# A change to a kernel

A Trainium2 kernel in raw Bass. Each change is traced through the code before it is run; then its result is given, and at the end why.

## The inputs

From the reference program:

~~~python
D_MODEL = 1024
BATCH = 1
SEQ = 256
DEPTH = 1
PLE_DIM = 256
GLA_HEADS = 4
GLA_DK = D_MODEL // 8
GLA_DV = D_MODEL // 4
GLA_GATE_RANK = 16
GLA_GATE_TAU = 16.0
GLA_CHUNK = 64
MOBA_HEADS = 8
MOBA_DH = D_MODEL // 8
MOBA_BLOCK = 256
MOBA_TOPK = 3
MOBA_QCHUNK = 32
D_FF = 4 * D_MODEL
EPS = 1e-6
IN_SPLITS = (
    GLA_HEADS * GLA_DK,
    GLA_HEADS * GLA_DK,
    GLA_HEADS * GLA_DV,
    GLA_GATE_RANK,
    GLA_HEADS * GLA_DV,
    MOBA_HEADS * MOBA_DH,
    MOBA_HEADS * MOBA_DH,
    MOBA_HEADS * MOBA_DH,
    D_MODEL,
    D_MODEL,
)
N_IN = sum(IN_SPLITS)
DEPTH_2 = 2
CHUNK = 64
N_MIXERS = 3
ALPHA = (2.0 * DEPTH_2) ** 0.25
BETA = (8.0 * DEPTH_2) ** -0.25
LN_EPS = 1e-5
RMS_EPS = 1e-6
SC_WIDTH = 3
MLA_HEADS = 8
QK_NOPE = 128
QK_ROPE = 64
V_HEAD = 128
Q_LORA = 3 * D_MODEL // 8
KV_LORA = D_MODEL // 4
ROPE_THETA = 10000.0
Q_BLOCK = 128
CONF_WIDTH = 31
D_FF_2 = 4 * D_MODEL
N_A = len(range(0, DEPTH_2, N_MIXERS))
N_B = len(range(1, DEPTH_2, N_MIXERS))
def setup_inputs(seed=0):
    out = dict(first_inputs(seed))
    for name, value in second_inputs(seed + 1).items():
        if name != "x":
            out[name + "_2"] = value
    return out
def setup_inputs(seed=0):
    import zlib
    import numpy as np
    out = dict(_drawn_inputs(seed))
    spreads = {}
    factors = {'gla_gate_w2': 2.744,
     'gla_gate_b': 6.634,
     'gla_out_norm': 5.575,
     'moba_q_norm': 8.0,
     'moba_k_norm': 8.0,
     'norm_ple': 8.0,
     'mla_g_q_2': 8.0,
     'mla_w_uq_2': 2.669,
     'mla_g_kv_2': 8.0,
     'mla_w_uk_2': 2.983}
    for name, (base, spread) in spreads.items():
        noise = np.random.default_rng([zlib.crc32(name.encode()), seed]).standard_normal(out[name].shape)
        drawn = base * np.exp(spread * noise) if base else spread * noise
        out[name] = __import__('jax').numpy.asarray(drawn.astype(out[name].dtype))
    for name, factor in factors.items():
        out[name] = (out[name] * factor).astype(out[name].dtype)
    return out
~~~

## The kernel

This version passes the check below. Parts that the changes do not touch are left out, as marked.

~~~python
import concourse.bass as bass
from concourse import mybir
from contextlib import ExitStack
SEQ, D, D_FF = 256, 1024, 4096
T = SEQ // 128
KD = D // 128
GLA_H, GLA_DK, GLA_DV, GLA_RANK, GLA_CHUNK = 4, 128, 256, 16, 64
HEADS, DH = 8, 128
PLE = 256
QL, KVL, NOPE, ROPE = 384, 256, 128, 64
CONV = 3
EPS, LN_EPS = 1e-6, 1e-5
# ... lines 13 to 16 left out
UNIT, SLOTS = 2048, 4
N_MIX = 44
N_FF = 32
# ... lines 20 to 24 left out
U_MLA = U_FF1 + N_FF
U_WO = U_MLA + 10
# ... lines 27 to 29 left out
C_COS, C_SIN, C_GM = 1152, 1216, 1280
N_CONST = 1408
V_CONV, V_GLA, V_QN, V_KN, V_GQ, V_GKV, N_VEC = 0, 24, 32, 33, 34, 37, 39
def program(nc, a, out):
# ... lines 34 to 36 left out
    def rows4(w, k0, c0, width, nk=4):
        return w[k0:k0 + nk * 128, c0:c0 + width].rearrange("(k p) c -> p k c", p=128)
# ... lines 39 to 56 left out
    units += [rows4(a["w_ple"][0], 0, 0, 1024, nk=2)] + four(a["w_ple_gate"][0])
# ... lines 58 to 62 left out
    units += [rows4(a["mla_w_dkv_2"][0], 512 * k, 0, KVL + ROPE) for k in range(2)]
    units += [rows4(a["mla_w_dq_2"][0], 512 * k, 0, QL) for k in range(2)]
    units += [a[n][0].rearrange("(k p) h d -> p k (h d)", p=128) for n in ("mla_w_uk_2", "mla_w_uv_2")]
    units += [rows4(a["mla_w_uq_2"][0], 0, 384 * q, 384, nk=3) for q in range(4)]
# ... lines 67 to 70 left out
    with ctx:
        def sb(name, cols, dt=f32, rows=128):
            return ctx.enter_context(nc.sbuf_tensor(name, [rows] + list(cols), dt))
        def sem(name):
            return ctx.enter_context(nc.semaphore(name))
# ... lines 76 to 78 left out
        X = sb("X", [T, D])
        XT_h = sb("XT_h", [KD, SEQ], f32r)
        XT_l = sb("XT_l", [KD, SEQ], f32r)
# ... lines 82 to 87 left out
        CST = sb("CST", [N_CONST])
        COLS = sb("COLS", [N_VEC + 1])
        ST = sb("ST", [160])
        R = sb("R", [11264])
# ... lines 92 to 96 left out
        ACC = ctx.enter_context(nc.psum_tensor("ACC", [128, 4, 512], f32))
# ... lines 98 to 113 left out
        COS = cut(CST, C_COS, T, 32)
        SIN = cut(CST, C_SIN, T, 32)
        GLA_MASK = cut(CST, C_GM, T, 64).bitcast(i32)
        vec = lambda i: COLS[:, i:i + 1]
        GQ, LA, GK, GV = cut(R, 0, T, 512), cut(R, 1024, T, 512), cut(R, 2048, T, 512), cut(R, 3072, T, 2, 512)
        GR, MQ = cut(R, 5120, T, 2, 512), cut(R, 0, T, 2, 512)
        GV, GR, MQ = (v.rearrange("p t b c -> p b t c") for v in (GV, GR, MQ))
# ... lines 121 to 126 left out
        SG0, Y0, Y1, SG1 = cut(R, 9216, T, 512), cut(R, 10240, T, 512), cut(R, 0, T, 512), cut(R, 1024, T, 512)
# ... lines 128 to 134 left out
        RELU, SQ, XN = cut(R, 0, 2, 512), cut(R, 1024, 2, 512), cut(R, 2048, T, D)
# ... lines 136 to 141 left out
        QPT, QPK = cut(R, 6144, 4, SEQ), cut(R, 7168, T, HEADS * ROPE)
        KPT, KPK = R[:, 8192:8448], cut(R, 8448, T, 2 * ROPE)
        CQ, CKV = cut(R, 8704, T, QL), cut(R, 9472, T, KVL)
# ... lines 145 to 162 left out
        rstd_ready, xn_ready = sem("rstd_ready"), sem("xn_ready")
        xt_psum, xt_hi, xt_lo = sem("xt_psum"), sem("xt_hi"), sem("xt_lo")
        x_ready, mv_ready = sem("x_ready"), sem("mv_ready")
# ... lines 166 to 176 left out
        sig_e, gr_ready = sem("sig_e"), sem("gr_ready")
# ... lines 178 to 184 left out
        ple_sb, pg_sig = sem("ple_sb"), sem("pg_sig")
# ... lines 186 to 191 left out
        def block_read(b):
            if b in (4, 5):
                return gr_ready, b - 3
            if b in (13, 15):
                return y_ready, (b - 11) // 2
            if b >= 12:
                return sig_e, {12: 3, 14: 4, 16: 5, 17: 6}[b]
# ... lines 199 to 205 left out
        def _(sp):
            def load(n, slot, view):
                nk, width = view.shape[1], view.shape[2]
                dst = RAW[:, slot, 0:nk * width].rearrange("p (k c) -> p k c", c=width)
                sp.dma_start(dst, view).then_inc(raw_ready[slot], 16)
            sp.dma_start(IDENT, a["consts"][:, C_ID:C_ID + 128]).then_inc(ident_loaded, 16)
            for t in range(T):
                sp.dma_start(X[:, t, :], a["x"][0, 128 * t:128 * t + 128, :]).then_inc(x_loaded[t], 16)
            sp.dma_start(LR_RAW, w_in[:, O_LR:O_LR + GLA_RANK].rearrange("(k p) c -> p k c", p=128)).then_inc(lr_loaded, 16)
            for n in range(N_UNITS):
# ... lines 216 to 222 left out
                if n + 1 in (U_FF0, U_FF1, U_FF2):
                    base, up, down = ffs[(U_FF0, U_FF1, U_FF2).index(n + 1)]
# ... lines 225 to 235 left out
            for t in range(T):
                sp.wait_ge(x_ready, 12 + t + 1)
                sp.dma_start(out[0, 128 * t:128 * t + 128, :], X[:, t, :]).then_inc(stored, 16)
            sp.wait_ge(stored, 16 * T)
        @block.gpsimd
        def _(pool):
# ... lines 242 to 262 left out
            def att_norm(j):
                p, PROB = j % 2, PROBS[j // HEADS]
                pool.wait_ge(rinv_ready, j + 1)
                pool.tensor_scalar(PROB[:, p, 0:128], PROB[:, p, 0:128], RINV[:, p, 0:1], None, ALU.mult).then_inc(sc_norm, 1)
                pool.tensor_scalar(PROB[:, p, 128:384], PROB[:, p, 128:384], RINV[:, p, 1:2], None,
                                   ALU.mult).then_inc(sc_norm, 1)
# ... lines 269 to 272 left out
            pool.wait_ge(xt_lo, 4)
            pool.memset(ZERO, 0.0).then_inc(const_set, 1)
            pool.wait_ge(xn_ready, 4)
            gain(GAIN, a["norm_ple"][0])
            for j, (g, b) in enumerate((("ln_mix_g_2", "ln_mix_b_2"), ("ln_ff_g_2", "ln_ff_b_2")) * 2):
                if j == 0:
                    pool.wait_ge(xn_ready, 6)
                else:
                    pool.wait_ge(x_ready, 6 + 2 * j)
# ... lines 282 to 289 left out
        def _(act):
            own = [0]
            def chain(ins):
                own[0] += 1
                ins.then_inc(act_self, 1)
                act.wait_ge(act_self, own[0])
            def hi(n, slot, turn, width=UNIT, old=True):
# ... lines 297 to 299 left out
                act.activation(HI[:, slot, 0:width], RAW[:, slot, 0:width], ACT.Copy).then_inc(hi_ready, 1)
            def hi_at(n):
                if n < N_UNITS:
                    w = UNIT if units[n] is None else UNIT_K[n] * UNIT_C[n]
                    hi(n, n % SLOTS, 16 * (n // SLOTS + 1), w, n >= SLOTS)
            def rstd(dst, src, scale, eps):
                chain(act.activation(dst, src, ACT.Ln, bias=eps, scale=scale))
                return act.activation(dst, dst, ACT.Exp, scale=-0.5)
            def xt_split(e, t):
                act.wait_ge(xt_psum, 2 * e + t + 1)
                act.activation(XT_h[:, :, 128 * t:128 * t + 128],
                               C[:, 2 * t:2 * t + 2, :].rearrange("p b (k s) -> p (b k) s", s=128), ACT.Copy).then_inc(xt_hi, 1)
            def rms(r, tiles=range(T)):
                for t in tiles:
# ... lines 314 to 316 left out
                    else:
                        act.wait_ge(x_ready, 2 * (r - 1) + t + 1)
                    junk = XN0 if r == 0 else XN
                    chain(act.activation(junk[:, t, :], X[:, t, :], ACT.Square, accum_out=SS[:, t:t + 1]))
                    rstd(RSTD[:, t:t + 1], SS[:, t:t + 1], 1.0 / D, EPSC).then_inc(rstd_ready, 1)
            def ln(j, tiles=range(T)):
                for t in tiles:
                    act.wait_ge(mv_ready, 2 * j + t + 1)
                    rstd(RSTD[:, t:t + 1], MVAR[:, t, 1:2], 1.0, LNEPSC).then_inc(rstd_ready, 1)
            def att_exp(j):
                p, PROB = j % 2, PROBS[j // HEADS]
                act.wait_ge(sc_max, j + 1)
                act.activation(PROB[:, p, 0:128], PROB[:, p, 0:128], ACT.Exp, bias=NMAX[:, p, 0:1],
                               accum_out=RSUM[:, p, 0:1])
                act.activation(PROB[:, p, 128:384], PROB[:, p, 128:384], ACT.Exp, bias=NMAX[:, p, 1:2],
# ... lines 332 to 340 left out
            def feed_forward(f, base):
# ... lines 342 to 351 left out
                for half in range(2):
                    squares(0, half, base + half)
                    square(0, half)
                    hi_at(base + half + SLOTS)
                def step(i, i_unit, par, peel):
                    for q in range(4):
# ... lines 358 to 360 left out
                        if peel:
                            hi_at(base + 2 + 4 * i + q + SLOTS)
# ... lines 363 to 370 left out
            hi_at(0)
# ... lines 372 to 375 left out
            for n in range(1, SLOTS):
                hi_at(n)
# ... lines 378 to 388 left out
            sig_of = {4: GR[:, 0], 5: GR[:, 1], 12: SG0, 14: SG0, 16: SG1, 17: SG0}
# ... lines 390 to 396 left out
                rstd(RQ[:, r], SSQ[:, r], 1.0 / DH, EPSC).then_inc(m_rstd, 1)
            for u in range(N_MIX):
                b = u // 2
                if u % 2 and b < 18:
                    src = ACC[:, 2 * (b % 2):2 * (b % 2) + 2, :]
                    if b in sig_of:
# ... lines 403 to 409 stand in the diff
                            act.wait_ge(kd_ready, 2)
                        if b == 10:
                            act.wait_ge(g2_psum, GLA_H)
                        act.activation(blocks[b], src, ACT.Copy).then_inc(blk_sb, 1)
                if u == 0:
                    setup_rest()
                if u == 1:
                    act.wait_ge(z_psum, 1)
                    zz = C[:, 0:2, :]
                    chain(act.activation(LA, zz, ACT.Abs))
                    chain(act.activation(LA, LA, ACT.Exp, scale=-1.0))
                    act.activation(LA, LA, ACT.Ln, bias=ONEC, scale=1.0).then_inc(z_l, 1)
                if u == 3:
                    act.wait_ge(cum_psum, 1)
                    cb = C[:, 0:2, :].rearrange("p b (h s) -> p (b h) s", s=SEQ)
                    act.activation(QD, cb, ACT.Exp)
                    act.activation(KDT, cb, ACT.Exp, scale=-1.0)
                    act.activation(LA, C[:, 2:4, :], ACT.Exp).then_inc(cum_exp, 1)
                for h in range(GLA_H):
# ... lines 429 to 431 left out
                    if u == 11 + 2 * h:
# ... lines 433 to 436 left out
                        chain(r)
                        rstd(GSS, GSS, 1.0 / GLA_DV, EPSC).then_inc(g2_rstd, 1)
                    if u == 12 + 2 * h:
                        act.wait_ge(g3_psum, h + 1)
                        for j in range(2):
                            act.activation(HT_h[:, 2 * h + j, :], C[:, 3, 256 * j:256 * j + 256], ACT.Copy,
                                           scale=vec(V_GLA + 2 * h + j)).then_inc(g3_hi, 1)
# ... lines 444 to 446 left out
                if 0 <= h < HEADS:
                    act.wait_ge(m2_psum, h + 1)
                    act.activation(QKT[:, h % 2, 0:256], C[:, 0, 0:256], ACT.Copy, scale=vec(V_QN)).then_inc(m2_q, 1)
# ... lines 450 to 455 left out
                if u in (38, 40):
                    k = 2 * (u - 38)
                    act.wait_ge(xt_psum, 3 + (u - 38) // 2)
                    act.activation(XT_h[:, k:k + 4, :], C[:, k // 2:k // 2 + 2, :].rearrange("p b (k s) -> p (b k) s", s=SEQ),
                                   ACT.Copy).then_inc(xt_hi, 1)
                if u < N_MIX - 2:
                    hi_at(u + SLOTS)
            def finish_pair(last, e, scales=None):
                for t in range(T):
                    if scales is not None:
                        scales[0](scales[1], (t,))
                    xt_split(e, t)
                hi_at(last - 1 + SLOTS)
                hi_at(last + SLOTS)
            finish_pair(U_FF0 - 1, 2, (rms, 1))
            feed_forward(0, U_FF0)
            rms(2)
            for t in range(T):
                act.wait_ge(tail, 3) if t == 0 else act.wait_ge(unit_used, U_PLE + 1)
                act.activation(PLEO[:, t, :], C[:, 2 * t:2 * t + 2, :].rearrange("p b c -> p (b c)"), ACT.Copy).then_inc(ple_sb, 1)
            finish_pair(U_PLE - 1, 3)
            for q in range(3):
                hi_at(U_PLE + q + SLOTS)
            for t in range(T):
                act.wait_ge(tail, 4) if t == 0 else act.wait_ge(unit_used, U_CONV)
                act.activation(SG[:, t, :], ACC[:, 2 * t:2 * t + 2, :].rearrange("p b c -> p (b c)"),
                               ACT.Sigmoid).then_inc(pg_sig, 1)
            finish_pair(U_CONV - 1, 4)
            for q in range(12):
# ... lines 485 to 490 left out
                hi_at(n + SLOTS)
# ... lines 492 to 495 left out
            for q in range(2):
                hi_at(U_CONVO + q + SLOTS)
            finish_pair(U_FF1 - 1, 5, (ln, 0))
            feed_forward(1, U_FF1)
            finish_pair(U_MLA - 1, 6, (ln, 1))
            def latent(i, junk, bank, width, last):
                act.wait_ge(unit_used, last + 1)
                for t in range(T):
                    r = act.activation(junk[:, t, :], ACC[:, bank + t, 0:width], ACT.Square,
                                       accum_out=GSS[:, t:t + 1])
                chain(r)
                rstd(RQ[:, 2 * i:2 * i + 2], GSS, 1.0 / width, EPSC).then_inc(l_rstd, 1)
                act.wait_ge(l_rstd, i + 1)
            def latent_high(ks, psum, bank0):
                act.wait_ge(l_psum, psum)
# ... lines 511 to 523 stand in the diff
            act.wait_ge(unit_used, U_MLA + 5)
            act.activation(KNT, ACC[:].rearrange("p b (h s) -> p (b h) s", s=SEQ), ACT.Copy).then_inc(kn_sb, 1)
            hi_at(U_MLA + 4 + SLOTS)
            act.wait_ge(unit_used, U_MLA + 6)
            act.activation(VT, C[:].rearrange("p (t b) c -> p t (b c)", t=T), ACT.Copy).then_inc(v_sb, 1)
            hi_at(U_MLA + 5 + SLOTS)
            scale = float(NOPE + ROPE) ** -0.5
            for s in range(4 + HEADS + 2):
                if s < 4:
                    n = U_MLA + 6 + s
                    act.wait_ge(unit_used, n + 1)
                    act.activation(QNT[:, 2 * s:2 * s + 2, :].rearrange("p a b -> p (a b)"), ACC[:, 2 * (s % 2), :],
                                   ACT.Copy, scale=scale).then_inc(uq_nope, 1)
                if 1 <= s < 5:
                    act.wait_ge(qp_psum, s)
                    act.activation(QPT[:, s - 1, :], C[:, 0, 0:256], ACT.Copy, scale=scale).then_inc(qp_sb, 1)
# ... lines 540 to 545 left out
                if s < 4:
                    hi_at(n + SLOTS)
                if s in (8, 9):
                    hi_at(U_WO + s - 8 + SLOTS)
# ... lines 550 to 553 left out
        def _(dve):
            own = [0]
            def chain(ins):
                own[0] += 1
                ins.then_inc(dve_self, 1)
                dve.wait_ge(dve_self, own[0])
            def low(n, slot, width=UNIT):
                dve.wait_ge(hi_ready, n + 1)
                dve.tensor_tensor(LO[:, slot, 0:width], RAW[:, slot, 0:width], HI[:, slot, 0:width].bitcast(f32),
                                  ALU.subtract).then_inc(lo_ready, 1)
            def low_at(n):
                if n < N_UNITS:
                    low(n, n % SLOTS, UNIT if units[n] is None else UNIT_K[n] * UNIT_C[n])
            def xt_low(e, t):
                dve.wait_ge(xt_hi, 2 * e + t + 1)
                s = slice(128 * t, 128 * t + 128)
                dve.tensor_tensor(XT_l[:, :, s], C[:, 2 * t:2 * t + 2, :].rearrange("p b (k s) -> p (b k) s", s=128),
                                  XT_h[:, :, s].bitcast(f32), ALU.subtract).then_inc(xt_lo, 1)
            gains = [0]
            def rms_apply(r, e=None):
                gains[0] += 1
                dve.wait_ge(gain_loaded, 16 * gains[0])
                dst, g = (XN0, GAIN0) if r == 0 else (XN, GAIN)
                for t in range(T):
                    dve.wait_ge(rstd_ready, 2 * r + t + 1)
                    dve.scalar_tensor_tensor(dst[:, t, :], X[:, t, :], RSTD[:, t:t + 1], g, ALU.mult,
                                             ALU.mult).then_inc(xn_ready, 1)
                    if e is not None:
                        xt_low(e, t)
            def finish_pair(last, e):
                for t in range(T):
                    xt_low(e, t)
                low_at(last - 1 + SLOTS)
                low_at(last + SLOTS)
            def add_to_x(pair, last_unit):
                for t in range(T):
                    dve.wait_ge(tail, pair) if t == 0 else dve.wait_ge(unit_used, last_unit + 1)
                    dve.tensor_tensor(X[:, t, :], X[:, t, :], ACC[:, 2 * t:2 * t + 2, :].rearrange("p b c -> p (b c)"),
                                      ALU.add).then_inc(x_ready, 1)
            def layer_norm(j, pair, last_unit, e=None):
                gains[0] += 2
                for t in range(T):
                    x = X[:, t, :]
                    dve.wait_ge(tail, pair) if t == 0 else dve.wait_ge(unit_used, last_unit + 1)
                    if t == 1 and e is not None:
                        xt_low(e, 0)
                    chain(dve.scalar_tensor_tensor(x, x, ALPHA, ACC[:, 2 * t:2 * t + 2, :].rearrange("p b c -> p (b c)"),
                                                   ALU.mult, ALU.add))
                    dve.bn_stats(BN[:, t, 0:6], X[:, t, 0:512])
                    chain(dve.bn_stats(BN[:, t, 6:12], X[:, t, 512:1024]))
# ... lines 604 to 606 left out
                    chain(dve.scalar_tensor_tensor(x, x, MVAR[:, t, 0:1], GAIN, ALU.subtract, ALU.mult))
                    dve.wait_ge(rstd_ready, 6 + 2 * j + t + 1)
                    dve.scalar_tensor_tensor(x, x, RSTD[:, t:t + 1], BIAS, ALU.mult, ALU.add).then_inc(x_ready, 1)
                if e is not None:
                    xt_low(e, 1)
                    low_at(last_unit - 1 + SLOTS)
                    low_at(last_unit + SLOTS)
            def att_scores(j, table, slope):
# ... lines 615 to 618 left out
                chain(dve.scalar_tensor_tensor(PROB[:, p, :], table, slope, C[:, 1, 0:384], ALU.mult, ALU.add))
                dve.tensor_reduce(NMAX[:, p, 0:1], PROB[:, p, 0:128], AX.X, ALU.max, negate=True)
                dve.tensor_reduce(NMAX[:, p, 1:2], PROB[:, p, 128:384], AX.X, ALU.max, negate=True).then_inc(sc_max, 1)
            def att_inverse(j):
# ... lines 623 to 626 left out
                dve.reciprocal(RINV[:, p, :], RSUM[:, p, :]).then_inc(rinv_ready, 1)
# ... lines 628 to 631 left out
            def feed_forward(f, base):
                def square(c, par, half):
                    k = 4 * par + 2 * half
                    dve.wait_ge(ff_relu, c * 2 + (16 * f + half + 1))
                    dve.tensor_tensor(SQ[:, half, :], RELU[:, half, :], RELU[:, half, :], ALU.mult).then_inc(ff_sq, 1)
# ... lines 637 to 641 left out
                for half in range(2):
                    square(0, 0, half)
                    low_at(base + half + SLOTS)
# ... lines 645 to 651 left out
                for q in range(4):
                    if q < 2:
                        square(7, 1, q)
                    low_at(base + 26 + q + SLOTS)
            rms_apply(0)
            low_at(0)
            for t in range(T):
                xt_low(0, t)
            dve.wait_ge(lr_split, 1)
# ... lines 661 to 668 stand in the diff
                dve.wait_ge(m_sq, i + 1)
                dve.tensor_reduce(SSQ[:, r], MSQ.rearrange("p t (h d) -> p t h d", d=DH), AX.X, ALU.add).then_inc(m_ssq, 1)
                dve.wait_ge(m_rstd, i + 1)
# ... lines 672 to 692 stand in the diff
                    k = 2 * (u - 38)
                    dve.wait_ge(xt_hi, 3 + (u - 38) // 2)
                    dve.tensor_tensor(XT_l[:, k:k + 4, :], C[:, k // 2:k // 2 + 2, :].rearrange("p b (k s) -> p (b k) s", s=SEQ),
                                      XT_h[:, k:k + 4, :].bitcast(f32), ALU.subtract).then_inc(xt_lo, 1)
                if u == 0:
                    dve.wait_ge(p_hi, 1)
                    dve.tensor_tensor(PT_l[:].rearrange("p a b -> p (a b)"), C[:, 3, :],
# ... lines 700 to 703 left out
                if u == 4:
                    dve.wait_ge(cum_exp, 1)
                    dec = QD.rearrange("p h (n c) -> p h n c", c=GLA_CHUNK)[:, :, :, GLA_CHUNK - 1]
                    chain(dve.tensor_copy(DEC, dec))
                    dve.wait_ge(qt_psum, 1)
                    dve.scalar_tensor_tensor(QD, C[:, 2:4, :].rearrange("p b (h s) -> p (b h) s", s=SEQ),
                                             float(GLA_DK) ** -0.5, QD, ALU.mult, ALU.mult).then_inc(qd_ready, 1)
                if u == 5:
                    dve.wait_ge(kt_psum, 1)
                    dve.tensor_tensor(KDT, C[:, 0:2, :].rearrange("p b (h s) -> p (b h) s", s=SEQ), KDT,
                                      ALU.mult).then_inc(kd_ready, 1)
                    dve.tensor_tensor(GK, GK, LA, ALU.mult).then_inc(kd_ready, 1)
                for h in range(GLA_H):
                    if u == 10 + 2 * h:
# ... lines 718 to 725 left out
                        for n in (1, 2):
                            r = dve.scalar_tensor_tensor(S[:, n, :], S[:, n - 1, :], DEC[:, h, n:n + 1],
                                                         KV_of(n), ALU.mult, ALU.add)
                            if n == 1:
                                chain(r)
                        r.then_inc(g1_ready, 1)
                    if u == 11 + 2 * h:
                        dve.wait_ge(g2_rstd, h + 1)
                        dve.wait_ge(gr_ready, 1 + h // 2)
                        if h >= 1:
                            dve.wait_ge(g3_psum, h)
                        for t in range(T):
                            r = dve.scalar_tensor_tensor(OTOK[:, t, :], C[:, 2, 256 * t:256 * t + 256], GSS[:, t:t + 1],
                                                         GRt[:, t, GLA_DV * h:GLA_DV * h + GLA_DV], ALU.mult, ALU.mult)
                        r.then_inc(g2_ready, 1)
                    if u == 12 + 2 * h:
                        for j in range(2):
                            dve.wait_ge(g3_hi, 2 * h + 2)
                            dve.scalar_tensor_tensor(HT_l[:, 2 * h + j, :], C[:, 3, 256 * j:256 * j + 256],
                                                     vec(V_GLA + 2 * h + j), HT_h[:, 2 * h + j, :].bitcast(f32),
                                                     ALU.mult, ALU.subtract).then_inc(g3_lo, 1)
# ... lines 747 to 749 left out
                if 0 <= h < HEADS:
                    dve.wait_ge(m2_q, h + 1)
                    dve.tensor_scalar(QKT[:, h % 2, 256:512], C[:, 0, 256:512], vec(V_KN), float(DH) ** -0.5,
                                      ALU.mult, ALU.mult).then_inc(m2_k, 1)
                if 1 <= h < HEADS + 1:
                    att_scores(h - 1, DIST, 2.0 ** (-h))
                if 3 <= h < HEADS + 3:
                    att_low(h - 3)
                if u < N_MIX - 2:
# ... lines 759 to 766 stand in the diff
                low_at(U_FF0 - 2 + half + SLOTS)
            feed_forward(0, U_FF0)
            add_to_x(2, U_PLE - 1)
            rms_apply(2)
            finish_pair(U_PLE - 1, 3)
            for q in range(3):
                low_at(U_PLE + q + SLOTS)
            for t in range(T):
                dve.wait_ge(pg_sig, t + 1)
                s = SG[:, t, :]
                dve.wait_ge(ple_sb, 2)
                chain(dve.tensor_tensor(s, s, PLEO[:, t, :], ALU.mult))
                dve.tensor_tensor(X[:, t, :], X[:, t, :], s, ALU.add).then_inc(x_ready, 1)
            finish_pair(U_CONV - 1, 4)
            chain(dve.memset(Z[:, :, 0:2], 0.0))
            for q in range(12):
# ... lines 783 to 785 left out
                if part == 1:
                    dve.wait_ge(cv_c, pair + 1)
                    dve.tensor_tensor(Z[:, :, 2:258], bank, CS[:, pair % 2, :].rearrange("p (a s) -> p a s", a=2),
                                      ALU.mult).then_inc(cv_z, 1)
# ... lines 790 to 792 left out
                    for tap in (2, 1, 0):
                        for j in range(2):
                            w = vec(V_CONV + 8 * tap + 2 * pair + j)
                            z = Z[:, j, tap:tap + 256]
                            if tap == 2:
                                r = dve.tensor_scalar(VB[:, j, :], z, w, None, ALU.mult)
                            else:
                                r = dve.scalar_tensor_tensor(VB[:, j, :], z, w, VB[:, j, :], ALU.mult, ALU.add)
                        chain(r)
                low_at(n + SLOTS)
                if part == 2:
                    dve.tensor_tensor(VB, VB, bank, ALU.mult).then_inc(cv_v, 1)
# ... lines 805 to 808 left out
            for q in range(2):
                low_at(U_CONVO + q + SLOTS)
            layer_norm(0, 5, U_FF1 - 1, 5)
            feed_forward(1, U_FF1)
            layer_norm(1, 6, U_MLA - 1, 6)
            def latent(i, dst, bank, width):
                dve.wait_ge(l_rstd, i + 1)
                for t in range(T):
                    dve.tensor_scalar(dst[:, t, :], ACC[:, bank + t, 0:width], RQ[:, 2 * i + t:2 * i + t + 1], None,
                                      ALU.mult).then_inc(l_norm, 1)
            def latent_low(ks, high, low_bank):
                for i, k in enumerate(ks):
                    dve.wait_ge(l_hi, high[i])
                    dve.scalar_tensor_tensor(HT_l[:, k, :], C[:, low_bank + i // 2, 256 * (i % 2):256 * (i % 2) + 256],
                                             vec(LATENT_GAIN[k]), HT_h[:, k, :].bitcast(f32), ALU.mult,
                                             ALU.subtract).then_inc(l_lo, 1)
            def rope(dst, x1, x2, cos, sin):
                shape = list(x1.shape)
                n = shape[1] * shape[2] * (shape[3] if len(shape) == 4 else 1)
                tmp = [RT[:, i, 0:n] for i in range(2)]
                if len(shape) == 4:
                    tmp = [v.rearrange("p (t h c) -> p t h c", h=shape[2], c=32) for v in tmp]
                    cos, sin = (v.unsqueeze(2).broadcast_to(shape) for v in (cos, sin))
                else:
                    tmp = [v.rearrange("p (t c) -> p t c", c=32) for v in tmp]
                for d, f1, f2, op in ((dst[0], cos, sin, ALU.subtract), (dst[1], sin, cos, ALU.add)):
                    dve.tensor_tensor(tmp[0], x1, f1, ALU.mult)
                    chain(dve.tensor_tensor(tmp[1], x2, f2, ALU.mult))
                    r = dve.tensor_tensor(d, tmp[0], tmp[1], op)
# ... lines 838 to 852 stand in the diff
            for s in range(4 + HEADS + 2):
                if s < 4:
                    n = U_MLA + 6 + s
                    dve.wait_ge(unit_used, n + 1)
                    if s:
                        dve.wait_ge(uq_rope, s)
                    pe_part = ACC[:, 2 * (s % 2) + 1, 0:256].rearrange("p (t h c) -> p t h c", t=T, c=ROPE)
                    qp = QPK.rearrange("p t (g h c) -> p t g h c", h=2, c=ROPE)[:, :, s]
                    rope((qp[:, :, :, 0:32], qp[:, :, :, 32:64]), pe_part[:, :, :, 0:32], pe_part[:, :, :, 32:64], COS,
                         SIN).then_inc(uq_rope, 1)
# ... lines 863 to 868 left out
                if s < 4:
                    low_at(n + SLOTS)
                if s in (8, 9):
                    low_at(U_WO + s - 8 + SLOTS)
# ... lines 873 to 876 left out
        def _(pe):
            def three(dst, s_h, s_l, m_h, m_l, first, last):
                pe.matmul(dst, s_h, m_h, start=first, stop=False, skip_group_check=True)
                pe.matmul(dst, s_h, m_l, start=False, stop=False, skip_group_check=True)
                return pe.matmul(dst, s_l, m_h, start=False, stop=last, skip_group_check=True)
            def tokens_out(n, src_h, src_l, k0, bank, first, last, nk=4, width=512):
                slot = n % SLOTS
                pe.wait_ge(lo_ready, n + 1)
                for t in range(T):
                    s = slice(128 * t, 128 * t + 128)
                    for k in range(nk):
                        w = slice(k * width, k * width + width)
                        m = three(bank(t), src_h[:, k0 + k, s], src_l[:, k0 + k, s], HI[:, slot, w], LO[:, slot, w],
                                  first and k == 0, last and k == nk - 1)
                m.then_inc(unit_used, 1)
            def tokens_pair(ns, src_h, src_l, k0s, banks, first, last, inputs=None, ends_stage=False, width=512, nk=4):
# ... lines 893 to 899 stand in the diff
                        for k in range(nk):
                            w = slice(k * width, k * width + width)
                            m = three(banks(t, i), src_h[:, k0s[i] + k, s], src_l[:, k0s[i] + k, s],
                                      HI[:, n % SLOTS, w], LO[:, n % SLOTS, w], first[i] and k == 0,
                                      last[i] and k == nk - 1)
                        if t == 1:
                            m.then_inc(unit_used, 1)
                    if t == 0 and ends_stage:
                        m.then_inc(tail, 1)
            def last_four(base, src_h, src_l, ready):
                for c in range(2):
                    pe.wait_ge(*ready(0))
                    tokens_out(base + c, src_h, src_l, 0, lambda t: ACC[:, 2 * t + c, :], True, False)
                pe.wait_ge(*ready(1))
                tokens_pair((base + 2, base + 3), src_h, src_l, (4, 4), lambda t, i: ACC[:, 2 * t + i, :], (False, False),
                            (True, True), ends_stage=True)
            def features_out(n, slot, dst, src_h, src_l, k0=0, nk=KD, width=256, tiles=(0, 1), inc=True):
                pe.wait_ge(lo_ready, n + 1)
                for i, j in enumerate(tiles):
                    for k in range(nk):
                        w = slice(k * width + 128 * j, k * width + 128 * j + 128)
                        m = three(dst(i), HI[:, slot, w], LO[:, slot, w], src_h[:, k0 + k, :], src_l[:, k0 + k, :],
                                  k == 0, k == nk - 1)
# ... lines 923 to 930 stand in the diff
                    for k in range(KD):
# ... lines 932 to 937 stand in the diff
                for t in range(T):
                    dst = C[:, 1, 0:128] if t == 0 else C[:, 1, 128:384]
                    for i, (q, k) in enumerate(parts):
                        m = pe.matmul(dst, q[:, 128 * t:128 * t + 128], k[:, 0:128 * (t + 1)], start=(i == 0),
                                      stop=(i == len(parts) - 1), skip_group_check=True)
                m.then_inc(sc_psum, 1)
# ... lines 944 to 959 left out
            def feed_forward(f, base, e):
                pe.wait_ge(const_set, 8)
                for bank in range(4):
                    pe.matmul(ACC[:, bank, :], ZERO[:, 0:128], ZERO[:, 128:640], start=True, stop=False,
                              skip_group_check=True)
                def up(c, slot0, n0):
                    for half in range(2):
                        pe.wait_ge(ff_relu, c * 2 + (16 * f + half - 1))
                        features_out(n0 + half, (slot0 + half) % SLOTS, lambda i: C[:, half, 256 * i:256 * i + 256], XT_h, XT_l)
                def down(c, par, slot0, n0):
                    for half in range(2):
# ... lines 971 to 973 left out
                        for t in range(T):
                            s = slice(128 * t, 128 * t + 128)
                            for k in range(4):
                                w = slice(512 * k, 512 * k + 512)
                                m = three(ACC[:, 2 * t + half, :], HT_h[:, 4 * par + k, s], HT_l[:, 4 * par + k, s],
                                          HI[:, slot, w], LO[:, slot, w], False, False)
                        m.then_inc(unit_used, 1)
                pe.wait_ge(xt_lo, 2 * e + 2)
                for half in range(2):
                    features_out(base + half, (base + half) % SLOTS, lambda i: C[:, half, 256 * i:256 * i + 256], XT_h, XT_l)
# ... lines 984 to 990 left out
                tokens_pair((base + 30, base + 31), HT_h, HT_l, (4, 4), lambda t, i: ACC[:, 2 * t + i, :], (False, False),
                            (True, True), ends_stage=True)
            pe.wait_ge(ident_loaded, 16)
            transpose_x(0, XN0, lambda t: (xn_ready, t + 1))
            pe.wait_ge(xt_lo, 2)
            for u in range(N_MIX):
                b = u // 2
                if u < 36:
# ... lines 999 to 1001 left out
                    src_h, src_l = (HT_h, HT_l) if b in (13, 15) else (XT_h, XT_l)
                    if b == 13 and u % 2 == 0:
                        pe.wait_ge(g3_lo, 2 * GLA_H)
                    tokens_out(u, src_h, src_l, 4 * (u % 2), lambda t: ACC[:, 2 * (b % 2) + t, :], u % 2 == 0, u % 2 == 1)
                elif u < 40:
# ... lines 1007 to 1009 left out
                    tokens_out(u, OT_h, OT_l, 4 * kh, lambda t: ACC[:, 2 * c + t, :], kh == 0, kh == 1)
                elif u < 42:
                    pe.wait_ge(xt_lo, 3)
                    pe.wait_ge(y_ready, 4)
                    tokens_out(u, XT_h, XT_l, 0, lambda t: ACC[:, 2 * t + u - 40, :], True, False)
                elif u == 42:
                    pe.wait_ge(xt_lo, 4)
                    tokens_pair((42, 43), XT_h, XT_l, (4, 4), lambda t, i: ACC[:, 2 * t + i, :], (False, False),
                                (True, True), ends_stage=True)
                if u == 0:
                    pe.wait_ge(lr_split, 2)
                    for t in range(T):
                        s = slice(128 * t, 128 * t + 128)
                        for k in range(KD):
                            m = three(C[:, 0, GLA_RANK * t:GLA_RANK * t + GLA_RANK], XT_h[:, k, s], XT_l[:, k, s],
# ... lines 1025 to 1056 left out
                for at, src, bank, done, before in ((4, GQ, 2, qt_psum, 1), (5, GK, 0, kt_psum, 2)):
                    if u == at:
                        pe.wait_ge(blk_sb, before)
                        pe.wait_ge(cum_exp, 1)
                        for h in range(GLA_H):
                            for t in range(T):
                                m = pe.transpose(C[:, bank + h // 2, 256 * (h % 2) + 128 * t:256 * (h % 2) + 128 * t + 128],
                                                 src[:, t, 128 * h:128 * h + 128], IDENT)
# ... lines 1065 to 1105 left out
                if 0 <= h < HEADS:
# ... lines 1107 to 1112 left out
                    for i, src in enumerate((MQ, MK)):
                        for t in range(T):
                            m = pe.transpose(C[:, 0, 256 * i + 128 * t:256 * i + 128 * t + 128],
                                             src[:, h // 4, t, 128 * (h % 4):128 * (h % 4) + 128], IDENT)
# ... lines 1117 to 1136 left out
            transpose_x(2, XN, lambda t: (xn_ready, 2 + t + 1))
            feed_forward(0, U_FF0, 2)
            pe.wait_ge(lo_ready, U_PLE + 1)
            for t in range(T):
                s = slice(128 * t, 128 * t + 128)
                for c in range(2):
                    for k in range(2):
                        w = slice(1024 * k + 512 * c, 1024 * k + 512 * c + 512)
# ... lines 1145 to 1153 stand in the diff
            pe.wait_ge(xt_lo, 10)
            for q in range(12):
                n, pair, part = U_CONV + q, q // 3, q % 3
                if q >= 4:
                    old, opart = (q - 4) // 3, (q - 4) % 3
                    pe.wait_ge((cv_c, cv_z, cv_v)[opart], old + 1)
                features_out(n, n % SLOTS, lambda i: C[:, q % 4, 256 * i:256 * i + 256], XT_h, XT_l)
# ... lines 1161 to 1171 stand in the diff
                        for t in range(T):
                            m = pe.transpose(C[:, 2, 256 * i + 128 * t:256 * i + 128 * t + 128],
                                             CKV[:, t, 128 * i:128 * i + 128], IDENT)
                    m.then_inc(l_psum, 1)
                    for t in range(T):
                        m = pe.transpose(C[:, 3, 128 * t:128 * t + 128], KPK[:, t, :], IDENT)
                    m.then_inc(kp_psum, 1)
            def latent_q():
                pe.wait_ge(l_norm, 5)
                for k in range(3):
                    for t in range(T):
                        m = pe.transpose(C[:, k // 2, 256 * (k % 2) + 128 * t:256 * (k % 2) + 128 * t + 128],
# ... lines 1184 to 1194 stand in the diff
            for t in (1, 0):
                if t == 0:
                    pe.wait_ge(l_lo, 5)
                s = slice(128 * t, 128 * t + 128)
                for c in range(2):
                    for k in range(2):
                        w = slice(1024 * k + 512 * c, 1024 * k + 512 * c + 512)
# ... lines 1202 to 1204 left out
            def project_q(q):
                n = U_MLA + 6 + q
# ... lines 1207 to 1213 left out
                nope, rot = ACC[:, 2 * (q % 2), :], ACC[:, 2 * (q % 2) + 1, :]
# ... lines 1215 to 1234 left out
            for s in range(4 + HEADS + 2):
# ... lines 1236 to 1240 left out
                if 0 <= h < HEADS:
                    pe.wait_ge(qp_sb, h // 2 + 1)
                    pe.wait_ge(uq_nope, h // 2 + 1)
                    r = slice(ROPE * (h % 2), ROPE * (h % 2) + ROPE)
# ... lines 1245 to 1249 left out
                if s in (8, 9):
                    pe.wait_ge(o_lo, HEADS + 4)
                    pe.wait_ge(uq_rope, 4)
                    tokens_out(U_WO + s - 8, OT_h, OT_l, 0, lambda t: ACC[:, 2 * t + s - 8, :], True, False)
            pe.wait_ge(o_lo, 2 * HEADS)
            tokens_pair((U_WO + 2, U_WO + 3), OT_h, OT_l, (4, 4), lambda t, i: ACC[:, 2 * t + i, :], (False, False),
                        (True, True), ends_stage=True)
            transpose_x(7, X, lambda t: (x_ready, 10 + t + 1))
# ... lines 1258 to 1263 left out
def _constants(np):
# ... lines 1265 to 1274 left out
    freq = np.float32(10000.0) ** (-np.arange(0, ROPE, 2, dtype=np.float32) / np.float32(ROPE))
# ... lines 1276 to 1281 left out
def kernel(**inputs):
# ... lines 1283 to 1288 left out
    for name in _INS + ["consts"]:
        v = _constants(_np) if name == "consts" else _np.ascontiguousarray(inputs[name])
# ... lines 1291 to 1296 left out
~~~

## The check

Each version is built for the chip and then run in the instruction-level simulator with its race detector on. The run must end, and the outputs must be finite and agree with the reference within bounds. A version can fail by a data race, a semaphore race, a deadlock, NaN or inf, wrong values, a read of memory that it has not written, or a refusal by the build. The simulator fills memory that was never written with NaN and refuses most reads of bytes that still belong to an earlier tile.

## Change 1, to the kernel above

~~~diff
--- before.py
+++ after.py
@@ -403,7 +403,7 @@
                         act.wait_ge(unit_used, u + 1)
                         if b in (14, 17):
                             act.wait_ge(y_ready, 1 if b == 14 else 2)
-                        act.activation(sig_of[b], src, ACT.Exp, scale=-1.0).then_inc(sig_e, 1)
+                        act.activation(sig_of[b], src, ACT.Sigmoid).then_inc(sig_e, 1)
                     elif b < 12:
                         act.wait_ge(unit_used, u + 1)
                         if b == 6:
@@ -511,13 +511,13 @@
                 for i, k in enumerate(ks):
                     act.activation(HT_h[:, k, :], C[:, bank0 + i // 2, 256 * (i % 2):256 * (i % 2) + 256], ACT.Copy,
                                    scale=vec(LATENT_GAIN[k])).then_inc(l_hi, 1)
-            latent(0, CKV, 2, KVL, U_MLA + 1)
+            latent(0, CKV, 0, KVL, U_MLA + 1)
             hi_at(U_MLA + SLOTS)
             latent_high((3, 4), 1, 2)
             act.wait_ge(kp_psum, 1)
             act.activation(KPT, C[:, 3, 0:256], ACT.Copy).then_inc(kp_sb, 1)
             hi_at(U_MLA + 1 + SLOTS)
-            latent(1, CQ, 0, QL, U_MLA + 3)
+            latent(1, CQ, 2, QL, U_MLA + 3)
             latent_high((0, 1, 2), 2, 0)
             for q in range(2, 4):
                 hi_at(U_MLA + q + SLOTS)
@@ -661,8 +661,6 @@
             dve.tensor_tensor(LR_l[:], LR_RAW, LR_h[:].bitcast(f32), ALU.subtract).then_inc(lr_split, 1)
             for n in range(1, SLOTS):
                 low_at(n)
-            sigs = [4, 5, 12, 14, 16, 17]
-            sig_of = {4: GR[:, 0], 5: GR[:, 1], 12: SG0, 14: SG0, 16: SG1, 17: SG0}
             moba_blocks = [MQ[:, 0], MQ[:, 1], MK[:, 0], MK[:, 1]]
             def moba_norm(i):
                 r = slice(8 * (i % 2), 8 * (i % 2) + 8)
@@ -672,21 +670,16 @@
                 v = moba_blocks[i].rearrange("p t (h d) -> p t h d", d=DH)
                 scales = RQ[:, r].rearrange("p (t h) -> p t h", t=T).unsqueeze(3).broadcast_to([128, T, 4, DH])
                 dve.tensor_tensor(v, v, scales, ALU.mult).then_inc(m_norm, 1)
-            def sigmoid_block(b):
-                s = sig_of[b]
-                dve.wait_ge(sig_e, sigs.index(b) + 1)
-                chain(dve.tensor_scalar(s, s, 1.0, None, ALU.add))
-                chain(dve.reciprocal(s, s))
-                if b in (4, 5):
-                    dve.tensor_tensor(s, s, ACC[:, 2 * (b % 2):2 * (b % 2) + 2, :], ALU.mult).then_inc(gr_ready, 1)
             for u in range(N_MIX):
                 b = u // 2
                 if u % 2 and b in (13, 15):
                     dve.wait_ge(unit_used, u + 1)
+                    dve.wait_ge(sig_e, 3 if b == 13 else 4)
                     dve.tensor_tensor(Y0 if b == 13 else Y1, SG0, ACC[:, 2:4, :], ALU.mult).then_inc(y_ready, 1)
                 if u in (37, 39):
                     y, s, p = (Y0, SG1, 0) if u == 37 else (Y1, SG0, 1)
                     dve.wait_ge(unit_used, u + 1)
+                    dve.wait_ge(sig_e, 5 if u == 37 else 6)
                     chain(dve.tensor_tensor(s, s, ACC[:, 2 * p:2 * p + 2, :], ALU.mult))
                     dve.tensor_tensor(y, y, s, ALU.add).then_inc(y_ready, 1)
                 if u in (38, 40):
@@ -759,8 +752,10 @@
                     low_at(u + SLOTS)
                 if 1 <= h < HEADS + 1:
                     att_inverse(h - 1)
-                if u % 2 == 0 and b - 1 in sig_of:
-                    sigmoid_block(b - 1)
+                if u in (9, 11):
+                    dve.wait_ge(sig_e, b - 3)
+                    g = GR[:, b - 4]
+                    dve.tensor_tensor(g, g, ACC[:, 2 * (b % 2):2 * (b % 2) + 2, :], ALU.mult).then_inc(gr_ready, 1)
             add_to_x(1, U_FF0 - 1)
             rms_apply(1, 2)
             for half in range(2):
@@ -838,15 +833,15 @@
                     if d is dst[0]:
                         chain(r)
                 return r
-            latent(0, CKV, 2, KVL)
+            latent(0, CKV, 0, KVL)
             kp = KPK.rearrange("p t (u c) -> p t u c", u=2)
-            chain(rope((kp[:, :, 0, 0:32], kp[:, :, 0, 32:64]), ACC[:, 2:4, KVL:KVL + 32],
-                       ACC[:, 2:4, KVL + 32:KVL + 64], COS, SIN))
+            chain(rope((kp[:, :, 0, 0:32], kp[:, :, 0, 32:64]), ACC[:, 0:2, KVL:KVL + 32],
+                       ACC[:, 0:2, KVL + 32:KVL + 64], COS, SIN))
             dve.tensor_copy(kp[:, :, 1, :], kp[:, :, 0, :]).then_inc(l_norm, 1)
             low_at(U_MLA + SLOTS)
             latent_low((3, 4), (2, 2), 2)
             low_at(U_MLA + 1 + SLOTS)
-            latent(1, CQ, 0, QL)
+            latent(1, CQ, 2, QL)
             latent_low((0, 1, 2), (4, 4, 5), 0)
             for q in range(2, 6):
                 low_at(U_MLA + q + SLOTS)
@@ -893,7 +888,7 @@
                 for t in range(T):
                     s = slice(128 * t, 128 * t + 128)
                     if inputs is not None:
-                        pe.wait_ge(*inputs(t))
+                        inputs(t)
                     for i, n in enumerate(ns):
                         if t == 0:
                             pe.wait_ge(lo_ready, n + 1)
@@ -923,8 +918,8 @@
                 if inc:
                     m.then_inc(unit_used, 1)
                 return m
-            def transpose_x(e, src, ready, free=None):
-                for t in range(T):
+            def transpose_x(e, src, ready, free=None, tiles=range(T)):
+                for t in tiles:
                     pe.wait_ge(*ready(t))
                     if free is not None:
                         pe.wait_ge(*free(t))
@@ -932,6 +927,9 @@
                         m = pe.transpose(C[:, 2 * t + k // 4, 128 * (k % 4):128 * (k % 4) + 128],
                                          src[:, t, 128 * k:128 * k + 128], IDENT)
                     m.then_inc(xt_psum, 1)
+            def next_input(e, src, ready, t):
+                transpose_x(e, src, lambda t: ready, tiles=(t,))
+                pe.wait_ge(xt_lo, 2 * e + t + 1)
             def att_score(j, parts):
                 if j:
                     pe.wait_ge(sc_max, j)
@@ -1145,9 +1143,11 @@
                         m = three(C[:, 2 * t + c, :], PT_h[:, k, s], PT_l[:, k, s], HI[:, U_PLE % SLOTS, w],
                                   LO[:, U_PLE % SLOTS, w], k == 0, k == 1)
                 m.then_inc(unit_used if t else tail, 1)
-            transpose_x(3, XN, lambda t: (xn_ready, 4 + t + 1), lambda t: (ple_sb, t + 1))
+            def gate_input(t):
+                pe.wait_ge(ple_sb, t + 1)
+                next_input(3, XN, (xn_ready, 4 + t + 1), t)
             tokens_pair((U_PLE + 1, U_PLE + 2), XT_h, XT_l, (0, 0), lambda t, i: ACC[:, 2 * t + i, :], (True, True),
-                        (False, False), inputs=lambda t: (xt_lo, 6 + t + 1))
+                        (False, False), inputs=gate_input)
             tokens_pair((U_PLE + 3, U_PLE + 4), XT_h, XT_l, (4, 4), lambda t, i: ACC[:, 2 * t + i, :], (False, False),
                         (True, True), ends_stage=True)
             transpose_x(4, X, lambda t: (x_ready, 4 + t + 1))
@@ -1161,11 +1161,10 @@
             last_four(U_CONVO, OT_h, OT_l, lambda kh: (cv_lo, 2 * kh + 2))
             transpose_x(5, X, lambda t: (x_ready, 6 + t + 1), lambda t: (cv_v, 4))
             feed_forward(1, U_FF1, 5)
-            transpose_x(6, X, lambda t: (x_ready, 8 + t + 1))
-            tokens_pair((U_MLA, U_MLA + 1), XT_h, XT_l, (0, 4), lambda t, i: ACC[:, 2 + t, 0:KVL + ROPE], (True, False),
-                        (False, True), inputs=lambda t: (xt_lo, 12 + t + 1), width=KVL + ROPE)
+            tokens_pair((U_MLA, U_MLA + 1), XT_h, XT_l, (0, 4), lambda t, i: ACC[:, t, 0:KVL + ROPE], (True, False),
+                        (False, True), inputs=lambda t: next_input(6, X, (x_ready, 8 + t + 1), t), width=KVL + ROPE)
             for k in range(2):
-                tokens_out(U_MLA + 2 + k, XT_h, XT_l, 4 * k, lambda t: ACC[:, t, 0:QL], k == 0, k == 1, width=QL)
+                tokens_out(U_MLA + 2 + k, XT_h, XT_l, 4 * k, lambda t: ACC[:, 2 + t, 0:QL], k == 0, k == 1, width=QL)
                 if k == 0:
                     pe.wait_ge(l_norm, 3)
                     for i in range(2):
@@ -1184,11 +1183,11 @@
                                          CQ[:, t, 128 * k:128 * k + 128], IDENT)
                 m.then_inc(l_psum, 1)
             pe.wait_ge(l_lo, 2)
-            for g in (2, 3, 0, 1):
-                if g == 0:
+            for g in range(4):
+                if g == 2:
                     latent_q()
                 features_out(U_MLA + 4, (U_MLA + 4) % SLOTS, lambda i: ACC[:, g, 256 * i:256 * i + 256], HT_h, HT_l, k0=3,
-                             nk=2, width=1024, tiles=(2 * g, 2 * g + 1), inc=(g == 1))
+                             nk=2, width=1024, tiles=(2 * g, 2 * g + 1), inc=(g == 3))
             n = U_MLA + 5
             pe.wait_ge(kp_sb, 1)
             pe.wait_ge(lo_ready, n + 1)
~~~

### Trace

1. The diff, in order.
- ACT loop: `sig_of` blocks use `ACT.Sigmoid` instead of `Exp(-x)`; ACC to GR/SG0/SG1, `sig_e`.
- ACT latents: CKV is read from ACC banks 0,1 and CQ from banks 2,3.
- DVE: `sigmoid_block` (add 1, reciprocal, GR product) goes; `sig_e` waits are added at u=27,31,37,39; the GR product moves to u=9,11.
- DVE latents and rope: the same bank swap.
- PE `tokens_pair`: `inputs(t)` is now called, not unpacked into a wait.
- PE `transpose_x` gains `tiles`; `next_input` is new (transpose one tile, wait `xt_lo`).
- PE gate: `transpose_x(3, ...)` is replaced by `gate_input` inside the first gate pair.
- PE MLA: `transpose_x(6, ...)` moves into the pair; the dkv/dq banks swap; the uk order becomes 0,1,2,3.

2. Sigmoid values. Formerly 1/(1+exp(-x)) took ACT plus two DVE steps; now ACT gives it directly. The destinations and shapes are unchanged, PSUM in and SBUF out, legal for ACT. `ACT.Sigmoid` already serves `SG`. The Trainium skill's ScalarE page puts sigmoid in its own table set, with a load placed before each activation that needs one, so the switch costs time only.

3. GR product. At u=9, b=4: wait `sig_e` 1, `GR[:, 0]`, ACC banks 0:2. At u=11, b=5: `sig_e` 2, `GR[:, 1]`, banks 2:4. Can DVE stick there? ACT increments at the start of u=9, after `unit_used` 10; PE unit 9 needs `low_at(9)`, issued at DVE u=5. The reader at u=11 waits `gr_ready` 1, now given at u=9; at u=15 it waits 2, given at u=11. PE reuse of these banks waits `gr_ready` through `block_read`. Closed.

4. SG blocks. `sig_e` order is b=4,5,12,14,16,17, giving 1..6. u=27 waits 3 (b=12, SG0) and u=31 waits 4 (b=14, SG0). u=37 waits 5 (b=16, SG1) and u=39 waits 6 (b=17, SG0). Could ACT overwrite SG0 early? b=14 waits `y_ready` 1 (u=27) and b=17 waits `y_ready` 2 (u=31). No cycle: each value comes from an earlier trip. Removing the helper also removes its `chain` waits, but the counter `own` falls with them, and u=37 still chains before reading `s`.

5. MLA banks. FF1 leaves tile 0 in banks 0,1 and tile 1 in 2,3. `next_input(6, ..., t=0)` waits `x_ready` 9, after DVE's reading of 0:2; dkv tile 0 writes bank 0 while DVE may read 2:4. Different banks, so no collision. Tile 1 waits `x_ready` 10, then writes bank 1; dq then writes 2,3. ACT and DVE read `ACC[:, 0 + t]` for CKV and `ACC[:, 2 + t]` for CQ, and rope reads `ACC[:, 0:2, 256:320]`. These agree with the new writers.

6. uk order. g=0,1 overwrite banks 0,1 after `l_norm` 3, by which DVE has finished CKV and rope. At g=2 `latent_q` waits `l_norm` 5, so CQ's reads of banks 2,3 are done. `inc=(g == 3)` is the last trip. Closed.

7. MLA pair: does PE stall between tiles? At t=0 it needs `xt_lo` 13, then `lo_ready` for units U_MLA and U_MLA+1. DVE's feed_forward ends with `low_at(base + 26 + q + SLOTS)`, q=0..3, that is base+30..base+33. With `U_MLA = U_FF1 + N_FF` and N_FF=32, base+33 is U_MLA+1. Both lows precede `layer_norm(1, ...)`, whose t=1 trip does `xt_low(e, 0)`. So tile 0 proceeds, and tile 1 follows `x_ready` 10.

8. Gate pair: the same question with units U_PLE+1 and U_PLE+2. FF0's base is U_PLE-32, since `add_to_x(2, U_PLE - 1)` takes its last unit as U_PLE-1. Its final lows reach base+33 = U_PLE+1. `low_at(U_PLE + 2)` therefore lies after feed_forward on DVE. It is in `finish_pair(U_PLE - 1, 3)`:
`for t in range(T): xt_low(e, t)`
`low_at(last - 1 + SLOTS)`
with last-1+4 = U_PLE+2. It stands after both `xt_low(3, 0)` and `xt_low(3, 1)`.

9. PE by hand. At t=0, `gate_input(0)` waits `ple_sb` 1 and `xn_ready` 5, transposes tile 0, raises `xt_psum` to 7 and waits `xt_lo` 7. ACT's `xt_split(3, 0)` waits `xt_psum` 7 and gives `xt_hi` 7; DVE's `xt_low(3, 0)` gives `xt_lo` 7. PE goes on: i=0 waits `lo_ready` U_PLE+2, met by unit U_PLE+1's low. Then i=1, still t=0: `if t == 0: pe.wait_ge(lo_ready, n + 1)` with n=U_PLE+2 needs `lo_ready` U_PLE+3.

10. The other engines at that moment. DVE is at `xt_low(3, 1)`, waiting `xt_hi` 2*3+1+1 = 8. ACT is at `xt_split(3, 1)`, waiting `xt_psum` 8; its `hi_at(U_PLE + 2)` also comes only after that loop. `xt_psum` 8 comes only from `gate_input(1)`, which PE reaches after finishing t=0 for i=0 and i=1. PE waits for DVE, DVE for ACT, ACT for PE.

11. Could another line raise `lo_ready` to U_PLE+3? `low` increments once per unit, in unit order: feed_forward stops at U_PLE+1, and `add_to_x` and `rms_apply(2)` contain no `low_at`. The next printed call is the one behind `xt_low(3, 1)`. Before the change, both transposes were issued ahead of the pair, so `xt_psum` reached 8 without `lo_ready`. The new interleaving removes that.

12. Weighing. The sigmoid rewiring and the MLA bank swap close on the printed waits. The gate pair's cycle depends on no timing: each engine runs its own stream in order, and each wait needs a later line of another. It comes before the MLA part, and no earlier fault was found. The forecast is that the kernel stops in the gate pair with PE, ACT and DVE waiting on each other.

Verdict before the run: it deadlocks (chance of passing: 3 in 100).

### Result

The version deadlocked.

~~~text
DeadlockException: Deadlock detected!
simulate(): machine quiescent with 36 timeline(s) still parked — deadlock:
  core 0 I-1016: parked on SemWait { wait: SyncWait { sync_type: semaphore, id: 122, ant_name: Some("xt_psum"), wait_mode: sem_ge_imm, wait_value: Some(8), wait_reg: None }, receive_overhead_ns: 8 }
  core 0 I-2073: parked on SemWait { wait: SyncWait { sync_type: semaphore, id: 123, ant_name: Some("xt_hi"), wait_mode: sem_ge_imm, wait_value: Some(8), wait_reg: None }, receive_overhead_ns: 7 }
  core 0 I-207: parked on SemWait { wait: SyncWait { sync_type: semaphore, id: 105, ant_name: Some("lo_ready"), wait_mode: sem_ge_imm, wait_value: Some(79), wait_reg: None }, receive_overhead_ns: 0 }
  core 0 I-434: parked on SemWait { wait: SyncWait { sync_type: semaphore, id: 125, ant_name: Some("x_ready"), wait_mode: sem_ge_imm, wait_value: Some(8), wait_reg: None }, receive_overhead_ns: 8 }
[cut]
~~~

## Trying a fix

Steps 8 to 11 found this cycle: I-1016 is ACT on `xt_psum` 8 and I-2073 DVE on `xt_hi` 8, and PE needs `lo_ready` 79, likely U_PLE+3; the printed I-207 is SP waiting for the same value. Unit U_PLE+2 must be split between the two tiles on both engines; I-434's `x_ready` 8 only follows.

~~~diff
--- before.py
+++ after.py
@@ -474,5 +474,7 @@
                 act.wait_ge(tail, 3) if t == 0 else act.wait_ge(unit_used, U_PLE + 1)
                 act.activation(PLEO[:, t, :], C[:, 2 * t:2 * t + 2, :].rearrange("p b c -> p (b c)"), ACT.Copy).then_inc(ple_sb, 1)
-            finish_pair(U_PLE - 1, 3)
+            for t in range(T):
+                xt_split(3, t)
+                hi_at(U_PLE + 2 + t)
             for q in range(3):
                 hi_at(U_PLE + q + SLOTS)
@@ -764,5 +766,7 @@
             add_to_x(2, U_PLE - 1)
             rms_apply(2)
-            finish_pair(U_PLE - 1, 3)
+            for t in range(T):
+                xt_low(3, t)
+                low_at(U_PLE + 2 + t)
             for q in range(3):
                 low_at(U_PLE + q + SLOTS)
~~~

After tile 0, ACT and DVE prepare U_PLE+2 without needing tile 1, so `lo_ready` reaches U_PLE+3 and PE can go on to `gate_input(1)`. Unit order and totals stay the same, and the reused slot belonged to U_PLE-2, finished before the gate. The remaining risk is the left-out waits inside `hi` and a fault in the MLA bank swap, whose printed waits close. A pass is likely. Chance of passing: 88 in 100.

The patched version passed the check.

The run confirms that splitting U_PLE+2 ahead of tile 1 frees the gate pair; the patched version was not run on a chip. It cures the fault and keeps the interleaving. It gives up one freedom: tile 1's `xt_split` and `xt_low` now stand behind that unit's split. "must be split between the two tiles" is too strong: `hi_at` and `low_at` for U_PLE+2 could also stand before tile 0's split.

## Why change 1 failed

The deciding rule is in the code and the message: each engine runs its own stream in order, so streams stop when each waits for an increment that stands behind another's wait. Before the change, `transpose_x(3, ...)` issued both tiles ahead of the pair. A chip would hang too (not run); the Trainium skill's hang page names unsatisfiable semaphore waits as a cause.

The trace in hindsight. Steps 8 to 10 decided it, and they hold. Recounted: `xt_psum` is 6 before the gate and 7 after tile 0.

Step 8 inferred FF0's base as U_PLE-32 because the definitions are left out; the printed 79 agrees, since 44+32+3 = 79. Step 7 took the MLA lows from DVE's calls, while parts of ACT's feed_forward are left out. The patched version passed with no hunk touching the sigmoid or latent bank lines, so those lines raised no fault in the simulator.

To carry over. When a change interleaves the production of an input tile with its use, list every semaphore the first tile's work needs and check that no other engine issues that increment behind a wait that, directly or through another engine, needs the second tile's production standing later in the waiting engine's own stream.
